# A change to a kernel

A Trainium2 kernel in raw Bass. Each change is traced through the code before it is run; then its result is given, and at the end why.

## The inputs

From the reference program:

~~~python
D_MODEL = 1024
BATCH = 1
SEQ = 1024
DEPTH = 1
ATT_HEADS = 4
ATT_QK_DIM = D_MODEL // 16
ATT_V_DIM = 2 * ATT_QK_DIM
ATT_WIDTH = ATT_HEADS * ATT_V_DIM
Q_COLS = ATT_HEADS * 2 * ATT_QK_DIM
Q_BLOCK = 128
LRU_WIDTH = D_MODEL // 4
LRU_BLOCKS = 4
LRU_BLOCK_DIM = LRU_WIDTH // LRU_BLOCKS
LRU_CONV = 4
LRU_C = 8.0
CONV_WIDTH = D_MODEL // 4
CONV_KERNEL = 31
COL_WIDTHS = (Q_COLS, Q_COLS, ATT_WIDTH, LRU_WIDTH, LRU_WIDTH, CONV_WIDTH, CONV_WIDTH)
IN_COLS = sum(COL_WIDTHS)
SPLIT_POINTS = tuple(sum(COL_WIDTHS[:i + 1]) for i in range(len(COL_WIDTHS) - 1))
V_START = 2 * Q_COLS
V_END = V_START + ATT_WIDTH
D_MIX = ATT_WIDTH + LRU_WIDTH + CONV_WIDTH
N_EXPERTS = 32
TOP_K = 4
D_EXPERT = D_MODEL
SWIGLU_LIMIT = 7.0
SWIGLU_ALPHA = 1.702
MOE_BLOCK = 128
LN_EPS = 1e-5
kernel_name = "hymba_style_diffattn_rglru_conformer_moe_deepnorm"
~~~

The reference program's inputs, by name, type and shape:

~~~text
x: float32 [1, 1024, 1024]
ln_in_g: float32 [1024]
ln_in_b: float32 [1024]
w_in: float32 [1, 1024, 2560]
lam_q1: float32 [1, 64]
lam_k1: float32 [1, 64]
lam_q2: float32 [1, 64]
lam_k2: float32 [1, 64]
subln_g: float32 [1, 128]
lru_conv_w: float32 [1, 4, 256]
lru_conv_b: float32 [1, 256]
lru_wa: float32 [1, 4, 64, 64]
lru_ba: float32 [1, 256]
lru_wx: float32 [1, 4, 64, 64]
lru_bx: float32 [1, 256]
lru_lambda: float32 [1, 256]
cf_conv_w: float32 [1, 31, 256]
cf_conv_b: float32 [1, 256]
cf_ln_g: float32 [1, 256]
cf_ln_b: float32 [1, 256]
w_out: float32 [1, 1024, 1024]
ln1_g: float32 [1, 1024]
ln1_b: float32 [1, 1024]
router_w: float32 [1, 1024, 32]
router_b: float32 [1, 32]
moe_w1: float32 [1, 32, 1024, 2048]
moe_b1: float32 [1, 32, 2048]
moe_w2: float32 [1, 32, 1024, 1024]
moe_b2: float32 [1, 32, 1024]
ln2_g: float32 [1, 1024]
ln2_b: float32 [1, 1024]
~~~

## The kernel

This version passes the check below. Parts that the changes do not touch are left out, as marked.

~~~python
import math
from contextlib import ExitStack
import concourse.bass as bass
from concourse import mybir
F32 = mybir.dt.float32
F32R = mybir.dt.float32r
F16 = mybir.dt.float16
BF16 = mybir.dt.bfloat16
I32 = mybir.dt.int32
U32 = mybir.dt.uint32
ALU = mybir.AluOpType
ACT = mybir.ActivationFunctionType
AX = mybir.AxisListType
P = 128
D = 1024
S = 1024
KT = D // P
TT = S // P
HALF = 512
EPS = 1e-5
ALPHA = 2.0 ** 0.25
HEADS = 4
DK = D // 16
# ... lines 24 to 28 left out
GROUP = D // 4
CT = GROUP // P
LRU_TAPS, CF_TAPS = 4, 31
LRU_C = 8.0
EXPERTS = 32
TOP_K = 4
LIMIT = 7.0
SWIGLU_ALPHA = 1.702
CAP = 256
# ... lines 38 to 44 stand in the diff
TILES = (1, 2)
BIG = 1 << 20
IN_PIECES = ["cf_a", "cf_b", "lru_x", "lru_y", "v0", "v1", "q0", "q1", "k0", "k1"]
IN_COLUMN = {"q0": 0, "q1": 256, "k0": 512, "k1": 768, "v0": 1024, "v1": 1280,
             "lru_x": 1536, "lru_y": 1792, "cf_a": 2048, "cf_b": 2304}
FRONT_SLOTS = 4
# ... lines 51 to 60 stand in the diff
    jobs += [(("mean", h), "dve") for h in range(2)]
    jobs += [(("v", t), "act") for t in (4, 5)]
    jobs += [(("gate", 0, w, h), "act") for w in ("a", "x") for h in range(2)]
    jobs += [(("v", t), "act") for t in (6, 7)]
    jobs += [(("var", h), "act") for h in range(2)]
    jobs += [(("in", "q0", c, h), "act") for c in range(CT) for h in range(2)]
    jobs += [(("gate", 1, w, h), "act") for w in ("a", "x") for h in range(2)]
    jobs += [(("in", p, c, h), "act") for p in ("q1", "k0", "k1") for c in range(CT) for h in range(2)]
    units = [(h, q) for h in range(HEADS) for q in range(TT)]
    for u, (h, q) in enumerate(units):
        jobs += [(("pT", h, q, g), "act") for g in range(q // 4 + 1)]
        if u:
            jobs += [(("o",) + units[u - 1], "dve")]
    jobs += [(("o",) + units[-1], "dve")]
    jobs += [(("oT", h, g), "act") for h in range(HEADS) for g in range(2)]
    for t in range(TT + 1):
        if t < TT:
            jobs += [(("mix", t, c), "dve") for c in range(2)]
        if t:
            jobs += [(("h1T", t - 1, g), "act") for g in range(2)] + [(("logit", t - 1), "dve")]
    jobs += [("rank", "dve")]
    return jobs
def hybrid_layer(nc, x, ln_in_g, ln_in_b, w_in, lam_q1, lam_k1, lam_q2, lam_k2, subln_g,
                 lru_conv_w, lru_conv_b, lru_wa, lru_ba, lru_wx, lru_bx, lru_lambda,
                 cf_conv_w, cf_conv_b, cf_ln_g, cf_ln_b, w_out, ln1_g, ln1_b,
                 router_w, router_b, moe_w1, moe_b1, moe_w2, moe_b2, ln2_g, ln2_b, out):
# ... lines 87 to 89 left out
    for engine in ("act", "dve"):
# ... lines 91 to 94 left out
    h1_rows = nc.dram_tensor("h1_rows", [S, D], F32).ap()
    b1_parts = nc.dram_tensor("b1_parts", [EXPERTS, 2, 2 * D], F32).ap()
    b2_parts = nc.dram_tensor("b2_parts", [EXPERTS, 2, D], F32).ap()
    y_rows = nc.dram_tensor("y_rows", [S * TOP_K + CAP, D], F32).ap()
    x_tiles = x[0].rearrange("(t p) d -> p t d", p=P)
    out_tiles = out[0].rearrange("(t p) d -> p t d", p=P)
    h1_tiles = h1_rows.rearrange("(t p) d -> p t d", p=P)
# ... lines 102 to 106 left out
    with ctx:
# ... lines 108 to 112 left out
        def sem(name):
            return ctx.enter_context(nc.semaphore(name))
        ring = sb("ring", [P, PIECES, KT * PIECE])
        h_res = sb("h_res", [P, TT, D])
        big = sb("big", [P, KT, S])
        scr = sb("scr", [P, 4, S])
        cfb = sb("cfb", [P, CT, S])
        lrx = sb("lrx", [P, CT, S])
        def slot(s):
            return ring[:, s, :].rearrange("p (k n) -> p k n", k=KT)
        x_in = ring[:, 6:10, :].rearrange("p s (t d) -> p (s t) d", d=D)
        b1_rows = ring[0:EXPERTS, 10, :]
        b2_rows = ring[0:EXPERTS, 11, D:2 * D]
        chan_rows = ring[0:CHAN_ROWS, 11, 0:GROUP]
        dpar_rows = ring[0:2 * KT + 1, 11, GROUP:GROUP + P]
        lam_in = ring[:, 11, HALF:HALF + 4 * DK].rearrange("p (a n) -> p a n", a=4)
        qT = ring[:, 6:8, :].rearrange("p s (h t) -> p (s h) t", h=2)
        kT = ring[:, 8:10, :].rearrange("p s (h t) -> p (s h) t", h=2)
        v = ring[:, 10:12, :].rearrange("p s (t n) -> p (s t) n", n=HALF)
        lry = ring[:, 4, :].rearrange("p (i s) -> p i s", i=CT)
        cfa = ring[:, 5, :].rearrange("p (i s) -> p i s", i=CT)
        pT = ring[:, 5, :].rearrange("p (b k q) -> p b k q", b=2, k=TT)
        hT = big
# ... lines 136 to 138 left out
        xc, ga, gx, mul = (scr[:, i, :] for i in range(4))
        alibi = scr[:, 2, :]
        h1T = big[:, 4, :].rearrange("p (k q) -> p k q", k=KT)
# ... lines 142 to 147 left out
        def alias(name, base, base_name, first, shape):
            row = 4 * math.prod(base.shape[2:])
            return nc.alloc_sbuf_tensor_at(name, shape, F32R, offset=at[base_name] + first * row)
        high = alias("high", ring, "ring", 4, [P, SPLIT, HK, HALF])
        low = alias("low", ring, "ring", 8, [P, SPLIT, HK, HALF])
# ... lines 153 to 162 stand in the diff
        lin = scr[:, 3, :].rearrange("p (t n) -> p t n", t=2)
        pick = scr[:, 2, :].bitcast(F16).rearrange("p (t s) -> p t s", t=TT)
        y_got = big[:, :, :].rearrange("p (b k) s -> p b k s", b=2)
        ident = sb("ident", [P, P])
        eps_t = sb("eps_t", [P, 1])
        pad = sb("pad", [P, 16])
        chan_mean = sb("chan_mean", [P, P])
        before = sb("before", [P, P], BF16)
        ones = sb("ones", [P, P], BF16)
        chan = sb("chan", [P, CT, CHAN_ROWS])
        dpar = sb("dpar", [P, 2 * KT + 1])
        ones_r = sb("ones_r", [P, P], F32R)
        gate_w = sb("gate_w", [P, 2, CT, P])
        router = sb("router", [P, KT, EXPERTS])
        router_bias = sb("router_bias", [P, EXPERTS])
        lam_s = sb("lam_s", [P, 8])
        soft = sb("soft", [P, 6, CT])
        decay = sb("decay", [P, 2, CT])
# ... lines 181 to 221 left out
        iota_g = sb("iota_g", [P, TABLE])
        iota_s = sb("iota_s", [P, CAP], F16)
        token_at = sb("token_at", [P, 2], I32)
        ps = ctx.enter_context(nc.psum_tensor("ps", [P, 8, HALF], F32))
# ... lines 226 to 231 stand in the diff
        w_loaded = [sem(f"w_loaded{i}") for i in range(FRONT_SLOTS)]
        raw_loaded = [sem(f"raw_loaded{i}") for i in range(RAW)]
        norm_loaded = [sem(f"norm_loaded{i}") for i in range(3)]
        const_ready = sem("const_ready")
# ... lines 236 to 257 left out
        soft_s = sem("soft_s")
        lam_s1 = sem("lam_s1")
# ... lines 260 to 274 left out
        h1_stored = sem("h1_stored")
# ... lines 276 to 278 left out
        alpha_ready = sem("alpha_ready")
# ... lines 280 to 287 left out
        high_ready = sem("high_ready")
        low_by_dve = sem("low_by_dve")
        low_by_pool = sem("low_by_pool")
# ... lines 291 to 302 left out
        b1_high = sem("b1_high")
# ... lines 304 to 306 left out
        ones_r_ready = sem("ones_r_ready")
# ... lines 308 to 315 left out
        def by_tiles(eng, left, body):
            with eng.If(left < P + 1):
                body(TILES[0])
            with eng.Else():
                body(TILES[1])
# ... lines 321 to 341 stand in the diff
            eng.wait_ge(job_full, NUMBER[name] + 1)
        def was_read(eng, name):
            eng.wait_ge(read_by[READER[name]], ORDINAL[name] + 1)
        @block.sync
        def _(sp):
            def w_in_piece(i):
                name = IN_PIECES[i]
                if i >= FRONT_SLOTS:
                    full(sp, LAST_USE[IN_PIECES[i - FRONT_SLOTS]])
                c = IN_COLUMN[name]
                sp.dma_start(slot(i % FRONT_SLOTS), w_in_v[:, :, c:c + PIECE]).then_inc(w_loaded[i % FRONT_SLOTS], 16)
            for i in range(4):
                sp.dma_start(x_in[:, 2 * i:2 * i + 2, :], x_tiles[:, 2 * i:2 * i + 2, :]).then_inc(x_loaded[i], 16)
            for i in range(len(IN_PIECES)):
                w_in_piece(i)
                if i == 1:
                    sp.dma_start(norm_rows[:, 0, :], ln_in_g.partition_broadcast(P)).then_inc(norm_loaded[0], 16)
                    sp.dma_start(norm_rows[:, 1, :], ln_in_b.partition_broadcast(P)).then_inc(norm_loaded[0], 16)
            for i in range(4):
                last = max(n for n in range(len(IN_PIECES)) if n % FRONT_SLOTS == i)
                full(sp, LAST_USE[IN_PIECES[last]])
                sp.dma_start(slot(i), w_out_v[:, :, i * PIECE:(i + 1) * PIECE]).then_inc(w_loaded[i], 16)
            full(sp, ("o",) + UNITS[-1])
            sp.wait_ge(score_read, 2 * len(UNITS))
            sp.dma_start(norm_rows[:, 0, :], ln1_g[0].partition_broadcast(P)).then_inc(norm_loaded[1], 16)
            sp.dma_start(norm_rows[:, 1, :], ln1_b[0].partition_broadcast(P)).then_inc(norm_loaded[1], 16)
            def expert_piece(e, n):
                p = n % PIECES
                if p < 8:
                    c, kh = (p // 2 % 2) * D + (p // 4) * HALF, p % 2
                    src = w1_v[e, :, HK * kh:HK * (kh + 1), c:c + HALF]
                else:
                    c, kh = (p % 2) * HALF, (p - 8) // 2
# ... lines 375 to 400 stand in the diff
            sp.wait_ge(out_stored, 16 * TT)
            sp.wait_ge(h1_stored, 16 * TT)
        @block.gpsimd
        def _(pool):
# ... lines 405 to 409 left out
            step(nc.gpsimd.memset(ident[:, :], 0.0))
            nc.gpsimd.affine_select(out=ident[:, :], in_=ident[:, :], compare_op=ALU.not_equal, fill=1.0,
                                    base=0, pattern=[[-1, P]], channel_multiplier=1).then_inc(const_ready, 1)
            step(nc.gpsimd.memset(gate_w[:, :, :, :], 0.0))
            for w, src in enumerate((lru_wa, lru_wx)):
                for i in range(CT):
                    for b in range(2):
                        pool.dma_start(gate_w[64 * b:64 * b + 64, w, i, 64 * b:64 * b + 64],
                                       src[0, 2 * i + b]).then_inc(gate_w_loaded, 16)
            nc.gpsimd.memset(chan_mean[:, :], 1.0 / GROUP)
            nc.gpsimd.memset(ones_t[:, :], 1.0)
            step(nc.gpsimd.memset(ones[:, :], 1.0))
            nc.gpsimd.affine_select(out=before[:, :], in_=ones[:, :], compare_op=ALU.is_gt, fill=0.0,
# ... lines 423 to 429 left out
            nc.gpsimd.iota(token_no[:, :], pattern=[[P, TT]], base=0, channel_multiplier=1,
                           allow_small_or_imprecise_dtypes=True).then_inc(const_ready, 1)
            pool.wait_ge(b1_high, 1)
            nc.gpsimd.tensor_tensor(b1_split[1], b1_rows, b1_split[0].bitcast(F32), ALU.subtract)
            nc.gpsimd.tensor_tensor(b2_split[1], b2_rows, b2_split[0].bitcast(F32), ALU.subtract).then_inc(b1_low, 1)
            pool.wait_ge(norm_loaded[0], 32)
            full(pool, ("hT", 1, KT - 1))
            for t in range(TT):
                step(nc.gpsimd.tensor_tensor(h_res[:, t, :], h_res[:, t, :], norm_rows[:, 0, :], ALU.mult))
                nc.gpsimd.tensor_tensor(h_res[:, t, :], h_res[:, t, :], norm_rows[:, 1, :],
                                        ALU.add).then_inc(h_rows_ready, 1)
# ... lines 441 to 461 left out
            pool.wait_ge(h1_stored, 16 * TT)
# ... lines 463 to 472 left out
            total = pool.value_load(ends_i[0:1, EXPERTS - 1:EXPERTS], min_val=EXPERTS, max_val=MAX_BLOCKS)
            with pool.Fori(0, total) as g:
# ... lines 475 to 487 left out
                pool.wait_ge(piece_done, g * PIECES + 7)
# ... lines 489 to 494 left out
            pool.wait_ge(xT_read, total * 2 + 2)
            pool.wait_ge(x_got, total * 32 + 32)
            pool.wait_ge(bias_loaded[0], total * 16 + 16)
            pool.wait_ge(y_stored, total * 32 + 32)
# ... lines 499 to 507 left out
        @block.scalar
        def _(act):
            n = [0]
            def step(ins):
# ... lines 512 to 526 stand in the diff
            for dst, src in loads:
                act.dma_start(dst, src).then_inc(params_loaded, 16)
            def finish(ins, name):
                ins.then_inc(read_by["act"], 1)
            act.wait_ge(eps_ready, 1)
            for hf in range(2):
                act.wait_ge(mean_ready, hf + 1)
                nc.scalar.activation(std[:, 4 * hf:4 * hf + 4], mv[:, 4 * hf:4 * hf + 4, 1], ACT.Sqrt,
                                     bias=eps_t[:, 0:1]).then_inc(std_ready, 1)
                act.wait_ge(norm_ready, hf + 1)
# ... lines 537 to 544 stand in the diff
            step(nc.scalar.mul(gain_o[:, :], dpar[:, 2 * KT:2 * KT + 1], 1.0 - LAM_INIT))
            def hT_read(hf, k):
# ... lines 547 to 565 stand in the diff
                full(act, name)
                if p == "cf_a":
                    finish(nc.scalar.copy(cfa[:, c, cols], bank(name)), name)
                elif p == "cf_b":
                    finish(nc.scalar.activation(cfb[:, c, cols], bank(name), ACT.Sigmoid), name)
                elif p == "lru_x":
                    finish(nc.scalar.copy(lrx[:, c, cols], bank(name)), name)
                elif p == "lru_y":
                    finish(nc.scalar.activation(lry[:, c, cols], bank(name), ACT.Gelu_apprx_tanh), name)
                else:
                    dst = qT if p[0] == "q" else kT
                    if (p, c, h) == ("q0", 0, 0):
                        act.wait_ge(b1_stored, 64)
                    finish(nc.scalar.copy(dst[:, 2 * int(p[1]) + c, cols], bank(name)), name)
            def v_read(t):
                full(act, ("v", t))
                finish(nc.scalar.copy(v[:, t, :], bank(("v", t))), None)
            def gate_read(i):
                for w, dst, row in (("a", ga, ROW_BA), ("x", gx, ROW_BX)):
                    for h in range(2):
                        full(act, ("gate", i, w, h))
                        if i and w == "a" and not h:
                            act.wait_ge(lru_ready, i)
                        finish(nc.scalar.activation(dst[:, h * HALF:(h + 1) * HALF], bank(("gate", i, w, h)),
                                                    ACT.Sigmoid, bias=chan[:, i, row:row + 1]), None)
# ... lines 591 to 593 left out
                step(nc.scalar.activation(mul, ga, ACT.Exp, scale=decay[:, 1, i:i + 1]))
                nc.scalar.activation(ga, ga, ACT.Exp, scale=decay[:, 0, i:i + 1]).then_inc(decays, 1)
                act.wait_ge(one_minus, i + 1)
                nc.scalar.activation(mul, mul, ACT.Sqrt).then_inc(root, 1)
            for p in ("cf_a", "cf_b"):
                for c in range(CT):
# ... lines 600 to 605 stand in the diff
            for p in ("lru_x", "lru_y"):
                for c in range(CT):
                    for h in range(2):
                        in_read(p, c, h)
            act.wait_ge(b1_low, 1)
            for i in range(2):
                act.dma_start(b1_parts[:, i, :], b1_split[i].bitcast(F32)).then_inc(b1_stored, 16)
                act.dma_start(b2_parts[:, i, :], b2_split[i].bitcast(F32)).then_inc(b1_stored, 16)
# ... lines 614 to 616 left out
            for h in range(2):
                was_read(act, ("mean", h))
                nc.scalar.activation(cfa[:, :, h * HALF:(h + 1) * HALF], cfb[:, :, h * HALF:(h + 1) * HALF],
# ... lines 620 to 622 left out
            for h in range(2):
                if not h:
                    full(act, ("var", 1))
                finish(nc.scalar.activation(cfa[:, 0, h * HALF:(h + 1) * HALF], bank(("var", h)), ACT.Sqrt,
                                            bias=eps_t[:, 0:1]), None)
            for c in range(CT):
# ... lines 629 to 632 left out
            for i in range(CT):
                nc.scalar.activation(cfb[:, i, :], cfb[:, i, :], ACT.Silu, bias=chan[:, i, ROW_CF_BETA:ROW_CF_BETA + 1],
                                     scale=chan[:, i, ROW_CF_G:ROW_CF_G + 1]).then_inc(cf_ready, 1)
            for p in ("q1", "k0", "k1"):
                for c in range(CT):
                    for h in range(2):
                        in_read(p, c, h)
            def exps(u):
                h, q = UNITS[u]
                act.wait_ge(top_ready, u + 1)
                for c in range(2):
                    m = maps[:, u % 2, c, 0:(q + 1) * P]
                    nc.scalar.activation(m, m, ACT.Exp, bias=ntop[:, u % 2, c:c + 1], scale=SCALE,
                                         accum_out=mass[:, u % 2, c:c + 1]).then_inc(exp_ready, 1)
            def map_read(u):
                h, q = UNITS[u]
                for g in range(q // 4 + 1):
                    k = min(4, q + 1 - 4 * g)
                    full(act, ("pT", h, q, g))
                    finish(nc.scalar.copy(pT[:, u % 2, 4 * g:4 * g + k, :],
                                          bank(("pT", h, q, g))[:, 0:k * P].rearrange("p (k q) -> p k q", q=P)), None)
# ... lines 654 to 660 left out
            for h in range(HEADS):
                for g in range(2):
                    full(act, ("oT", h, g))
                    finish(nc.scalar.activation(oT[:, h, g * HALF:(g + 1) * HALF], bank(("oT", h, g)), ACT.Copy,
                                                scale=gain_o[:, 0:1]), None)
            def h1T_read(t):
                for g in range(2):
                    full(act, ("h1T", t, g))
                    finish(nc.scalar.copy(h1T[:, 4 * g:4 * g + 4, :],
                                          bank(("h1T", t, g)).rearrange("p (k q) -> p k q", q=P)), None)
            for t in range(TT):
# ... lines 672 to 675 left out
                act.wait_ge(mix_norm, t + 1)
                nc.scalar.activation(h_res[:, t, :], h_res[:, t, :], ACT.Identity, bias=shift[:, t:t + 1],
                                     scale=inv[:, t:t + 1]).then_inc(mix_normed, 1)
            h1T_read(TT - 1)
            def split_high(g, n):
# ... lines 681 to 704 stand in the diff
                left = act.value_load(left_i[0:1, bass.ds(g, 1)], min_val=-BIG, max_val=BIG)
                row = act.value_load(row_i[0:1, bass.ds(g, 1)], min_val=0, max_val=S * TOP_K)
                def body(tiles):
                    def sigmoid(c):
                        act.wait_ge(hidden_read, g * 4 + (2 * c + 1))
# ... lines 710 to 713 left out
                    def aT_read_high(c):
                        act.wait_ge(aT_full, g * 2 + (c + 1))
                        dst = act_high[:, HK * c:HK * (c + 1), 0:tiles * P].rearrange("p k (t n) -> p t k n", n=P)
                        src = ps[:, 4 + 2 * c:4 + 2 * c + tiles, :].rearrange("p t (k n) -> p t k n", n=P)
                        nc.scalar.copy(dst, src).then_inc(aT_high_ready, 1)
                    def y_take(c):
                        act.wait_ge(piece_done, g * PIECES + (11 + c))
                        nc.scalar.copy(y_out[:, 0:tiles, c * HALF:(c + 1) * HALF],
                                       ps[:, 2 * c:2 * c + tiles, :]).then_inc(y_read, 1)
                    split_high(g, 4)
                    split_high(g, 5)
                    sigmoid(0)
                    split_high(g, 6)
                    split_high(g, 7)
                    split_high(g, 8)
                    split_high(g, 9)
                    aT_read_high(0)
                    sigmoid(1)
                    split_high(g, 10)
                    split_high(g, 11)
                    for th in range(2):
                        xT_read_high(g + 1, th)
                    split_high(g, 12)
                    aT_read_high(1)
                    split_high(g, 13)
                    act.wait_ge(y_stored, g * 32 + 32)
                    y_take(0)
                    split_high(g, 14)
                    y_take(1)
                    split_high(g, 15)
                    act.wait_ge(y_read, g * 2 + 4)
                    if tiles > 1:
                        act.dma_start(y_rows[bass.ds(row + P, P), :], y_out[:, 1, :]).then_inc(y_stored, 16)
                    else:
                        act.sem_inc(y_stored, 16)
# ... lines 749 to 754 stand in the diff
                nc.scalar.activation(h_res[:, t, :], h_res[:, t, :], ACT.Identity, bias=shift[:, t:t + 1],
                                     scale=inv[:, t:t + 1]).then_inc(fin_normed, 1)
        @block.vector
        def _(dve):
# ... lines 759 to 768 left out
            def finish(ins):
                ins.then_inc(read_by["dve"], 1)
            V.memset(eps_t[:, :], EPS).then_inc(eps_ready, 1)
            def row_stats(src, t):
                for c in range(2):
                    mark(V.bn_stats(stats[:, t % 2, 6 * c:6 * c + 6], src[:, c * HALF:(c + 1) * HALF]))
# ... lines 775 to 779 left out
            for hf in range(2):
                for t in range(4 * hf, 4 * hf + 4):
                    dve.wait_ge(x_loaded[t // 2], 16)
                    last = row_stats(x_in[:, t, :], t)
                    if t % 4 < 3:
                        mark(last)
                    else:
                        last.then_inc(mean_ready, 1)
# ... lines 788 to 793 stand in the diff
                                             scale=1.0, scalar=0.0, op0=ALU.mult, op1=ALU.add,
                                             accum_out=lam_s[:, i:i + 1])
                if i:
# ... lines 797 to 803 stand in the diff
            V.tensor_tensor(soft[:, 0, :], lam_c, soft[:, 4, :], ALU.min).then_inc(soft_s, 1)
            dve.wait_ge(soft_s, 2)
            V.tensor_scalar(soft[:, 2, :], soft[:, 1, :], 1.0, None, ALU.add).then_inc(soft_s, 1)
            dve.wait_ge(soft_s, 4)
            step(V.tensor_scalar(soft[:, 5, :], soft[:, 2, :], -1.0, 1e-30, ALU.add, ALU.max))
            step(V.reciprocal(soft[:, 5, :], soft[:, 5, :]))
            step(V.tensor_tensor(soft[:, 5, :], soft[:, 5, :], soft[:, 3, :], ALU.mult))
            step(V.scalar_tensor_tensor(soft[:, 2, :], soft[:, 2, :], 1.0, soft[:, 5, :], ALU.is_equal, ALU.add))
            step(V.tensor_tensor(soft[:, 2, :], soft[:, 2, :], soft[:, 1, :], ALU.mult))
            step(V.scalar_tensor_tensor(soft[:, 2, :], soft[:, 4, :], 0.0, soft[:, 2, :], ALU.max, ALU.add))
            V.tensor_scalar(decay[:, 0, :], soft[:, 2, :], -LRU_C, None, ALU.mult)
            V.tensor_scalar(decay[:, 1, :], soft[:, 2, :], -2.0 * LRU_C, None, ALU.mult).then_inc(decay_ready, 1)
            dve.wait_ge(lam_s1, 2)
# ... lines 817 to 829 stand in the diff
            settle()
            def tap(out_t, in_t, i, row, back, first_bias=None):
                w = chan[:, i, row:row + 1]
                if first_bias is not None:
                    return V.tensor_scalar(out_t, in_t, w, chan[:, i, first_bias:first_bias + 1], ALU.mult, ALU.add)
                return V.scalar_tensor_tensor(out_t[:, back:], in_t[:, :S - back], w, out_t[:, back:], ALU.mult, ALU.add)
            for j in range(CF_TAPS):
                for i in range(CT):
# ... lines 838 to 850 left out
            def lru(i):
                dve.wait_ge(decays, i + 1)
                step(V.tensor_scalar(mul, mul, -1.0, 1.0, ALU.mult, ALU.add))
                V.tensor_scalar(mul, mul, 1e-30, None, ALU.max).then_inc(one_minus, 1)
                step(V.tensor_tensor(gx, gx, xc, ALU.mult))
                dve.wait_ge(root, i + 1)
                step(V.tensor_tensor(gx, gx, mul, ALU.mult))
                step(V.tensor_tensor_scan(lrx[:, i, :], ga, gx, 0.0, ALU.mult, ALU.add))
                V.tensor_tensor(lrx[:, i, :], lrx[:, i, :], lry[:, i, :], ALU.mult).then_inc(lru_ready, 1)
            was_read(dve, ("in", "lru_y", 1, 1))
            dve.wait_ge(h_rows_ready, TT)
            lru_conv(0)
            for h in range(2):
                full(dve, ("mean", h))
                cols = slice(h * HALF, (h + 1) * HALF)
                mark(V.tensor_tensor(cfb[:, 0, cols], cfb[:, 0, cols], bank(("mean", h)), ALU.subtract))
# ... lines 867 to 892 left out
            def combine(u):
# ... lines 894 to 899 left out
                V.scalar_tensor_tensor(maps[:, u % 2, 0, 0:nk], maps[:, u % 2, 1, 0:nk], coef[:, u % 2, :],
                                       maps[:, u % 2, 0, 0:nk], ALU.mult, ALU.add).then_inc(map_ready, 1)
            def o_read(u):
# ... lines 903 to 907 left out
                V.tensor_tensor_reduce(out=sq_out[:, :], in0=o, in1=o, scale=1.0, scalar=0.0, op0=ALU.mult,
                                       op1=ALU.add, accum_out=o_sq[:, u:u + 1]).then_inc(o_ready, 1)
# ... lines 910 to 924 left out
            def mix_read(t):
# ... lines 926 to 931 left out
                row_stats(h_res[:, t, :], t).then_inc(mix_mean, 1)
# ... lines 933 to 938 left out
                V.tensor_tensor(h_res[:, t, :], h_res[:, t, :], norm_rows[:, 1, :], ALU.add).then_inc(h1_ready, 1)
# ... lines 940 to 954 left out
            def pick_block(g, expert):
                own = rank_of[:, bass.ds(expert, 1), :].rearrange("p e t -> p (e t)")
                V.tensor_scalar(rank_now[:, :], own, offset_f[:, bass.ds(g, 1)], None, ALU.add).then_inc(rank_step, 1)
# ... lines 958 to 1032 left out
            dve.wait_ge(low_by_dve, 3)
            total = dve.value_load(ends_i[0:1, EXPERTS - 1:EXPERTS], min_val=EXPERTS, max_val=MAX_BLOCKS)
            with dve.Fori(0, total) as g:
                left = dve.value_load(left_i[0:1, bass.ds(g, 1)], min_val=-BIG, max_val=BIG)
                after = dve.value_load(expert_i[0:1, bass.ds(g + 1, 1)], min_val=0, max_val=EXPERTS - 1)
                def body(tiles):
                    def clip(c, part):
                        dve.wait_ge(piece_done, g * PIECES + (4 * c + 2 * part + 2))
                        dst = (glu, lin)[part]
                        V.tensor_scalar(dst[:, 0:tiles, :], ps[:, 2 * part:2 * part + tiles, :], LIMIT,
                                        -LIMIT if part else None, ALU.min,
                                        ALU.max if part else ALU.bypass).then_inc(hidden_read, 1)
                    def product(c):
# ... lines 1046 to 1050 left out
                        V.scalar_tensor_tensor(lin[:, 0:tiles, :], lin[:, 0:tiles, :], 1.0, sig[:, 0:tiles, :],
                                               ALU.add, ALU.mult).then_inc(act_rows, 1)
                    def aT_read_low(c):
                        dve.wait_ge(aT_high_ready, g * 2 + (c + 1))
                        part = act_low[:, HK * c:HK * (c + 1), 0:tiles * P].rearrange("p k (t n) -> p t k n", n=P)
                        src = ps[:, 4 + 2 * c:4 + 2 * c + tiles, :].rearrange("p t (k n) -> p t k n", n=P)
                        rounded = act_high[:, HK * c:HK * (c + 1), 0:tiles * P].bitcast(F32)\
                            .rearrange("p k (t n) -> p t k n", n=P)
                        V.tensor_tensor(part, src, rounded, ALU.subtract).then_inc(aT_read, 1)
# ... lines 1060 to 1072 left out
                    split_low(dve, V, g, 10)
                    xT_read_low(g + 1)
                    split_low(dve, V, g, 12)
                    aT_read_low(1)
                    split_low(dve, V, g, 13)
# ... lines 1078 to 1086 stand in the diff
                                                    h_res[:, t, :], ALU.mult, ALU.add))
                    row_stats(h_res[:, t, :], t).then_inc(summed, 1)
                    dve.wait_ge(summed, t + 1)
                    dve.wait_ge(fin_std, t + 1)
                    norm_terms(t, t + 1).then_inc(fin_norm, 1)
                if t:
                    dve.wait_ge(fin_normed, t)
                    step(V.tensor_tensor(h_res[:, t - 1, :], h_res[:, t - 1, :], norm_rows[:, 0, :], ALU.mult))
                    V.tensor_tensor(h_res[:, t - 1, :], h_res[:, t - 1, :], norm_rows[:, 1, :], ALU.add).then_inc(out_ready, 1)
        @block.tensor
        def _(pe):
            T = nc.tensor
            def begin(name):
                if NUMBER[name] >= 4:
                    was_read(pe, JOBS[NUMBER[name] - 4][0])
# ... lines 1102 to 1112 stand in the diff
                    begin(("hT", hf, k))
                    for t in range(4):
                        if not k:
                            pe.wait_ge(normed, 4 * hf + t + 1)
                        last = T.transpose(bank(("hT", hf, k))[:, t * P:(t + 1) * P],
                                           h_res[:, 4 * hf + t, k * P:(k + 1) * P], ident[:, :])
                    end(last)
# ... lines 1120 to 1123 left out
            def in_write(p, c, h):
                name = ("in", p, c, h)
                w = loaded(p)
                begin(name)
                for k in range(KT):
                    last = T.matmul(bank(name), w[:, k, c * P:(c + 1) * P], hT[:, k, h * HALF:(h + 1) * HALF],
                                    start=k == 0, stop=k == KT - 1)
                end(last)
            def v_write(t):
                begin(("v", t))
                for c in range(2):
                    w = loaded(f"v{c}")
                    for k in range(KT):
                        last = T.matmul(bank(("v", t))[:, c * PIECE:(c + 1) * PIECE], hT[:, k, t * P:(t + 1) * P],
                                        w[:, k, :], start=k == 0, stop=k == KT - 1)
                end(last)
            def gate_write(i):
                pe.wait_ge(gate_w_loaded, 16 * 2 * CT * 2)
                pe.wait_ge(xc_ready, i + 1)
                for w, wn in enumerate(("a", "x")):
                    for h in range(2):
                        begin(("gate", i, wn, h))
                        end(T.matmul(bank(("gate", i, wn, h)), gate_w[:, w, i, :], xc[:, h * HALF:(h + 1) * HALF],
                                     start=True, stop=True))
            def channel_sum(kind, src):
                for h in range(2):
                    begin((kind, h))
                    if kind == "var":
                        pe.wait_ge(squared, h + 1)
                    for i in range(CT):
                        last = T.matmul(bank((kind, h)), chan_mean[:, :], src[:, i, h * HALF:(h + 1) * HALF],
                                        start=i == 0, stop=i == CT - 1)
                    end(last)
            hT_write(0)
            was_read(pe, ("hT", 0, KT - 1))
            was_read(pe, ("hT", 0, KT - 2))
            for p in ("cf_a", "cf_b"):
                for c in range(CT):
                    in_write(p, c, 0)
# ... lines 1163 to 1168 stand in the diff
            for p in ("lru_x", "lru_y"):
                for c in range(CT):
                    for h in range(2):
                        in_write(p, c, h)
            for t in range(4):
                v_write(t)
            pe.wait_ge(const_ready, 2)
# ... lines 1176 to 1183 left out
            for c in range(CT):
# ... lines 1185 to 1187 left out
            for p in ("q1", "k0", "k1"):
                for c in range(CT):
                    for h in range(2):
                        in_write(p, c, h)
            def scores(u):
                h, q = UNITS[u]
                for c in range(2):
                    if u:
                        pe.wait_ge(score_read, 2 * (u - 1) + c + 1)
                    for b in range(q // 4 + 1):
                        nk = min(HALF, (q + 1) * P - b * HALF)
                        last = T.matmul(ps[:, 2 * c + b, 0:nk], qT[DK * c:DK * (c + 1), h, q * P:(q + 1) * P],
                                        kT[DK * c:DK * (c + 1), h, b * HALF:b * HALF + nk], start=True, stop=True)
# ... lines 1201 to 1236 left out
            def mix_write(t):
                for c in range(2):
                    begin(("mix", t, c))
                    for i in (2 * c, 2 * c + 1):
                        if not t:
                            pe.wait_ge(w_loaded[i], BEFORE[i])
                        for k in range(KT):
                            src = oT[:, k, :] if k < 4 else lrx[:, k - 4, :] if k < 6 else cfb[:, k - 6, :]
# ... lines 1245 to 1262 left out
            pe.wait_ge(cf_ready, CT)
            pe.wait_ge(lru_ready, CT)
# ... lines 1265 to 1271 left out
            for t in range(TT + 1):
                dst = bank("rank")[:, t * EXPERTS:(t + 1) * EXPERTS]
# ... lines 1274 to 1295 left out
            pe.wait_ge(ones_r_ready, 1)
            pe.wait_ge(tables_ready, 1)
            total = pe.value_load(ends_i[0:1, EXPERTS - 1:EXPERTS], min_val=EXPERTS, max_val=MAX_BLOCKS)
            with pe.Fori(0, total) as g:
                left = pe.value_load(left_i[0:1, bass.ds(g, 1)], min_val=-BIG, max_val=BIG)
                def body(tiles):
                    def piece(p):
# ... lines 1303 to 1315 left out
                        for t in range(tiles):
                            dst = ps[:, 2 * part + t, :]
# ... lines 1318 to 1379 left out
~~~

## The check

Each version is built for the chip and then run in the instruction-level simulator with its race detector on. The run must end, and the outputs must be finite and agree with the reference within bounds. A version can fail by a data race, a semaphore race, a deadlock, NaN or inf, wrong values, a read of memory that it has not written, or a refusal by the build. The simulator fills memory that was never written with NaN and refuses most reads of bytes that still belong to an earlier tile.

## Change 1, to the kernel above

~~~diff
--- before.py
+++ after.py
@@ -38,7 +38,8 @@
 PIECE = 256
 HK = KT // 2
 PIECES = 12
-RAW = 3
+RAW = 6
+POOL_TURN = 3
 SPLIT = 4
 MAX_BLOCKS = (S * TOP_K + EXPERTS * CAP) // CAP
 TABLE = MAX_BLOCKS + 1
@@ -51,10 +52,10 @@
 ROW_LRU_W, ROW_LRU_B, ROW_BA, ROW_BX, ROW_LAMBDA = 0, 4, 5, 6, 7
 ROW_CF_W, ROW_CF_B, ROW_CF_G, ROW_CF_BETA, CHAN_ROWS = 8, 39, 40, 41, 42
 def evacuation_jobs():
-    jobs = [("chan", "act"), ("dpar", "act")]
+    jobs = [("dpar", "act")]
     jobs += [(("hT", 0, k), "act" if k % 2 else "dve") for k in range(KT)]
     jobs += [(("in", p, c, 0), "act") for p in ("cf_a", "cf_b") for c in range(CT)]
-    jobs += [(("hT", 1, k), "act" if k % 2 else "dve") for k in range(KT)]
+    jobs += [(("hT", 1, k), "act" if k % 2 else "dve") for k in range(KT)] + [("chan", "act")]
     jobs += [(("in", p, c, 1), "act") for p in ("cf_a", "cf_b") for c in range(CT)]
     jobs += [(("in", p, c, h), "act") for p in ("lru_x", "lru_y") for c in range(CT) for h in range(2)]
     jobs += [(("v", t), "act") for t in range(4)]
@@ -153,10 +154,11 @@
         xT_high, xT_low, act_high, act_low = (
             alias(name, big, "big", 2 * i, [P, KT, CAP]) for i, name in enumerate(("xT_high", "xT_low", "act_high", "act_low")))
         bias_now = alias("bias_now", cfb, "cfb", 0, [P, 2, 2, HALF])
-        raw = ring[:, 0:RAW, :].rearrange("p s (k n) -> p s k n", k=HK)
+        raw = [ring[:, i, :].rearrange("p (k n) -> p k n", k=HK) for i in range(3)] + \
+            [h_res[:, 2 * i:2 * i + 2, :].rearrange("p a (b n) -> p (a b) n", n=HALF) for i in range(3)]
         b1_split = [low[0:EXPERTS, i].rearrange("p k n -> p (k n)") for i in range(2)]
         b2_split = [high[0:EXPERTS, 2].rearrange("p k n -> p (k n)")[:, i * D:(i + 1) * D] for i in range(2)]
-        x_rows = ring[:, RAW, :].rearrange("p (t d) -> p t d", d=D)
+        x_rows = ring[:, 3, :].rearrange("p (t d) -> p t d", d=D)
         y_out = lrx
         glu = scr[:, 0, :].rearrange("p (t n) -> p t n", t=2)
         sig = scr[:, 1, :].rearrange("p (t n) -> p t n", t=2)
@@ -226,6 +228,7 @@
         def bank(name):
             return ps[:, 4 + NUMBER[name] % 4, :]
         x_loaded = [sem(f"x_loaded{i}") for i in range(4)]
+        dpar_loaded = sem("dpar_loaded")
         params_loaded = sem("params_loaded")
         gate_w_loaded = sem("gate_w_loaded")
         gather_go = sem("gather_go")
@@ -321,21 +324,21 @@
         LAST_USE = {p: ("v", TT - 1) if p[0] == "v" else ("in", p, CT - 1, 1) for p in IN_PIECES}
         USES = [sum(n % FRONT_SLOTS == i for n in range(len(IN_PIECES))) for i in range(FRONT_SLOTS)]
         BEFORE = [16 * (uses + 1) for uses in USES]
-        PARAM_LOADS = 16 * 20
+        PARAM_LOADS = 16 * 17
         def by_pool(n):
-            return n % RAW == RAW - 1
+            return n % POOL_TURN == POOL_TURN - 1
         def raw_count(g, n):
             return g * (16 * PIECES // RAW) + 16 * (n // RAW + 1)
         def high_count(g, n):
             return g * PIECES + (n + 1)
         def wait_low(eng, g, n):
             if by_pool(n):
-                eng.wait_ge(low_by_pool, g * (PIECES // RAW) + (n // RAW + 1))
+                eng.wait_ge(low_by_pool, g * (PIECES // POOL_TURN) + (n // POOL_TURN + 1))
             else:
-                eng.wait_ge(low_by_dve, g * (2 * PIECES // RAW) + (2 * (n // RAW) + n % RAW + 1))
+                eng.wait_ge(low_by_dve, g * (2 * PIECES // POOL_TURN) + (2 * (n // POOL_TURN) + n % POOL_TURN + 1))
         def split_low(eng, ops, g, n):
             eng.wait_ge(high_ready, high_count(g, n))
-            ops.tensor_tensor(low[:, n % SPLIT], raw[:, n % RAW], high[:, n % SPLIT].bitcast(F32),
+            ops.tensor_tensor(low[:, n % SPLIT], raw[n % RAW], high[:, n % SPLIT].bitcast(F32),
                               ALU.subtract).then_inc(low_by_pool if by_pool(n) else low_by_dve, 1)
         block = ctx.enter_context(nc.Block())
         def full(eng, name):
@@ -375,26 +378,32 @@
                     src = w2_v[e, :, HK * kh:HK * (kh + 1), c:c + HALF]
                 if not isinstance(e, int):
                     src = src.rearrange("a p k n -> (a p) k n")
-                sp.dma_start(raw[:, n % RAW], src).then_inc(raw_loaded[n % RAW], 16)
+                sp.dma_start(raw[n % RAW], src).then_inc(raw_loaded[n % RAW], 16)
             for t in range(TT):
                 sp.wait_ge(h1_ready, t + 1)
                 sp.dma_start(h1_tiles[:, t, :], h_res[:, t, :]).then_inc(h1_stored, 16)
             full(sp, ("mix", TT - 1, 1))
-            for n in range(RAW):
+            for n in range(3):
                 expert_piece(0, n)
-            wait_low(sp, 0, 0)
-            expert_piece(0, RAW)
+            sp.wait_ge(h1_stored, 16 * TT)
+            full(sp, ("h1T", TT - 1, 1))
+            for n in range(3, RAW):
+                expert_piece(0, n)
             sp.wait_ge(tables_ready, 1)
             total = sp.value_load(ends_i[0:1, EXPERTS - 1:EXPERTS], min_val=EXPERTS, max_val=MAX_BLOCKS)
             with sp.Fori(0, total) as g:
                 now = sp.value_load(expert_i[0:1, bass.ds(g, 1)], min_val=0, max_val=EXPERTS - 1)
                 after = sp.value_load(expert_i[0:1, bass.ds(g + 1, 1)], min_val=0, max_val=EXPERTS - 1)
-                for n in range(RAW + 1, RAW + 1 + PIECES):
+                for n in range(RAW, RAW + PIECES):
                     wait_low(sp, g, n - RAW)
                     expert_piece(bass.ds(now if n < PIECES else after, 1), n)
             sp.wait_ge(y_stored, total * 32 + 32)
             sp.dma_start(norm_rows[:, 0, :], ln2_g[0].partition_broadcast(P)).then_inc(norm_loaded[2], 16)
             sp.dma_start(norm_rows[:, 1, :], ln2_b[0].partition_broadcast(P)).then_inc(norm_loaded[2], 16)
+            for i in range(4):
+                if i < 3:
+                    sp.wait_ge(raw_loaded[3 + i], total * 32 + 16)
+                sp.dma_start(h_res[:, 2 * i:2 * i + 2, :], h1_tiles[:, 2 * i:2 * i + 2, :]).then_inc(x_loaded[i], 16)
             for t in range(TT):
                 sp.wait_ge(out_ready, t + 1)
                 sp.dma_start(out_tiles[:, t, :], h_res[:, t, :]).then_inc(out_stored, 16)
@@ -512,15 +521,17 @@
                 n[0] += 1
                 ins.then_inc(act_step, 1)
                 act.wait_ge(act_step, n[0])
+            for dst, src in ((dpar_rows[0:KT, :], ln_in_g.rearrange("(k p) -> k p", p=P)),
+                             (dpar_rows[KT:2 * KT, :], ln_in_b.rearrange("(k p) -> k p", p=P)),
+                             (dpar_rows[2 * KT:2 * KT + 1, :], subln_g)):
+                act.dma_start(dst, src).then_inc(dpar_loaded, 16)
             loads = [
                 (chan_rows[ROW_LRU_W:ROW_LRU_W + LRU_TAPS, :], lru_conv_w[0]), (chan_rows[ROW_LRU_B:ROW_LRU_B + 1, :], lru_conv_b),
                 (chan_rows[ROW_BA:ROW_BA + 1, :], lru_ba), (chan_rows[ROW_BX:ROW_BX + 1, :], lru_bx),
                 (chan_rows[ROW_LAMBDA:ROW_LAMBDA + 1, :], lru_lambda),
                 (chan_rows[ROW_CF_W:ROW_CF_W + CF_TAPS, :], cf_conv_w[0]), (chan_rows[ROW_CF_B:ROW_CF_B + 1, :], cf_conv_b),
                 (chan_rows[ROW_CF_G:ROW_CF_G + 1, :], cf_ln_g), (chan_rows[ROW_CF_BETA:ROW_CF_BETA + 1, :], cf_ln_b),
-                (dpar_rows[0:KT, :], ln_in_g.rearrange("(k p) -> k p", p=P)),
-                (dpar_rows[KT:2 * KT, :], ln_in_b.rearrange("(k p) -> k p", p=P)),
-                (dpar_rows[2 * KT:2 * KT + 1, :], subln_g), (b1_rows, moe_b1[0]), (b2_rows, moe_b2[0]),
+                (b1_rows, moe_b1[0]), (b2_rows, moe_b2[0]),
                 (router[:, :, :], router_w[0].rearrange("(k p) e -> p k e", p=P)),
                 (router_bias[:, :], router_b[0].partition_broadcast(P)),
             ] + [(lam_in[:, i, :], a[0].partition_broadcast(P)) for i, a in enumerate((lam_q1, lam_k1, lam_q2, lam_k2))]
@@ -537,8 +548,6 @@
                 for t in range(4 * hf, 4 * hf + 4):
                     nc.scalar.activation(h_res[:, t, :], x_in[:, t, :], ACT.Identity, bias=shift[:, t:t + 1],
                                          scale=inv[:, t:t + 1]).then_inc(normed, 1)
-            full(act, "chan")
-            finish(nc.scalar.copy(chan[:, :, :], bank("chan")[:, 0:CT * CHAN_ROWS].rearrange("p (i r) -> p i r", i=CT)), "chan")
             full(act, "dpar")
             finish(nc.scalar.copy(dpar[:, :], bank("dpar")[:, 0:2 * KT + 1]), "dpar")
             act.wait_ge(read_by["act"], ORDINAL["dpar"] + 1)
@@ -547,19 +556,8 @@
                 full(act, ("hT", hf, k))
                 finish(nc.scalar.activation(hT[:, k, hf * HALF:(hf + 1) * HALF], bank(("hT", hf, k)), ACT.Identity,
                                             bias=dpar[:, KT + k:KT + k + 1], scale=dpar[:, k:k + 1]), None)
-            lam_c = chan[:, :, ROW_LAMBDA]
-            act.wait_ge(soft_s, 1)
-            nc.scalar.activation(soft[:, 1, :], soft[:, 0, :], ACT.Exp).then_inc(soft_s, 1)
-            act.wait_ge(soft_s, 3)
-            nc.scalar.activation(soft[:, 3, :], soft[:, 2, :], ACT.Ln).then_inc(soft_s, 1)
-            act.wait_ge(lam_s1, 1)
-            nc.scalar.activation(lam_s[:, 2:4], lam_s[:, 0:2], ACT.Exp).then_inc(lam_s1, 1)
             for k in range(1, KT, 2):
                 hT_read(0, k)
-            nc.scalar.copy(b1_split[0], b1_rows)
-            nc.scalar.copy(b2_split[0], b2_rows).then_inc(b1_high, 1)
-            act.wait_ge(const_ready, 2)
-            nc.scalar.copy(ones_r[0:2, :], ones[0:2, :]).then_inc(ones_r_ready, 1)
             def in_read(p, c, h):
                 name = ("in", p, c, h)
                 cols = slice(h * HALF, (h + 1) * HALF)
@@ -600,6 +598,20 @@
                     in_read(p, c, 0)
             for k in range(1, KT, 2):
                 hT_read(1, k)
+            full(act, "chan")
+            finish(nc.scalar.copy(chan[:, :, :], bank("chan")[:, 0:CT * CHAN_ROWS].rearrange("p (i r) -> p i r", i=CT)), "chan")
+            act.wait_ge(params_loaded, PARAM_LOADS)
+            lam_c = chan[:, :, ROW_LAMBDA]
+            act.wait_ge(soft_s, 1)
+            nc.scalar.activation(soft[:, 1, :], soft[:, 0, :], ACT.Exp).then_inc(soft_s, 1)
+            act.wait_ge(soft_s, 3)
+            nc.scalar.activation(soft[:, 3, :], soft[:, 2, :], ACT.Ln).then_inc(soft_s, 1)
+            act.wait_ge(lam_s1, 1)
+            nc.scalar.activation(lam_s[:, 2:4], lam_s[:, 0:2], ACT.Exp).then_inc(lam_s1, 1)
+            nc.scalar.copy(b1_split[0], b1_rows)
+            nc.scalar.copy(b2_split[0], b2_rows).then_inc(b1_high, 1)
+            act.wait_ge(const_ready, 2)
+            nc.scalar.copy(ones_r[0:2, :], ones[0:2, :]).then_inc(ones_r_ready, 1)
             for p in ("cf_a", "cf_b"):
                 for c in range(CT):
                     in_read(p, c, 1)
@@ -681,24 +693,21 @@
                 act.wait_ge(raw_loaded[n % RAW], raw_count(g, n))
                 if n >= SPLIT:
                     act.wait_ge(piece_done, g * PIECES + (n - SPLIT + 1))
-                nc.scalar.copy(high[:, n % SPLIT], raw[:, n % RAW]).then_inc(high_ready, 1)
+                nc.scalar.copy(high[:, n % SPLIT], raw[n % RAW]).then_inc(high_ready, 1)
             def xT_read_high(g, th):
                 act.wait_ge(xT_full, g * 2 + (th + 1))
                 nc.scalar.copy(xT_high[:, :, th * P:(th + 1) * P],
                                ps[:, 4 + 2 * th:6 + 2 * th, :].rearrange("p b (k n) -> p (b k) n", n=P))\
                     .then_inc(xT_high_ready, 1)
-            for n in range(RAW):
+            for n in range(3):
                 split_high(0, n)
             act.wait_ge(gate_diff, 1)
             nc.scalar.activation(gates[:, :, :], gates[:, :, :], ACT.Exp).then_inc(gate_exp, 1)
             nc.scalar.copy(pad[:, 3:4], eps_t[:, :]).then_inc(y_read, 2)
             nc.scalar.copy(pad[:, 4:5], eps_t[:, :]).then_inc(y_stored, 32)
-            split_high(0, RAW)
+            split_high(0, 3)
             for th in range(2):
                 xT_read_high(0, th)
-            act.wait_ge(h1_stored, 16 * TT)
-            for t in range(TT):
-                nc.scalar.mul(h_res[:, t, :], h_res[:, t, :], ALPHA).then_inc(alpha_ready, 1)
             act.wait_ge(tables_ready, 1)
             total = act.value_load(ends_i[0:1, EXPERTS - 1:EXPERTS], min_val=EXPERTS, max_val=MAX_BLOCKS)
             with act.Fori(0, total) as g:
@@ -749,6 +758,9 @@
                     act.dma_start(y_rows[bass.ds(row, P), :], y_out[:, 0, :]).then_inc(y_stored, 16)
                 by_tiles(act, left, body)
             for t in range(TT):
+                act.wait_ge(x_loaded[t // 2], 32)
+                nc.scalar.mul(h_res[:, t, :], h_res[:, t, :], ALPHA).then_inc(alpha_ready, 1)
+            for t in range(TT):
                 act.wait_ge(summed, t + 1)
                 nc.scalar.activation(std[:, t:t + 1], mv[:, t, 1:2], ACT.Sqrt, bias=eps_t[:, 0:1]).then_inc(fin_std, 1)
                 act.wait_ge(fin_norm, t + 1)
@@ -788,6 +800,14 @@
                 dve.wait_ge(mean_ready, hf + 1)
                 dve.wait_ge(std_ready, hf + 1)
                 norm_terms(4 * hf, 4 * hf + 4).then_inc(norm_ready, 1)
+            was_read(dve, "dpar")
+            def hT_read(hf, k):
+                full(dve, ("hT", hf, k))
+                finish(V.tensor_scalar(hT[:, k, hf * HALF:(hf + 1) * HALF], bank(("hT", hf, k)),
+                                       dpar[:, k:k + 1], dpar[:, KT + k:KT + k + 1], ALU.mult, ALU.add))
+            for hf in range(2):
+                for k in range(0, KT, 2):
+                    hT_read(hf, k)
             dve.wait_ge(params_loaded, PARAM_LOADS)
             for i in range(2):
                 ins = V.tensor_tensor_reduce(out=sq_out[:, 0:DK], in0=lam_in[:, 2 * i, :], in1=lam_in[:, 2 * i + 1, :],
@@ -797,7 +817,6 @@
                     ins.then_inc(lam_s1, 1)
                 else:
                     step(ins)
-            was_read(dve, "dpar")
             was_read(dve, "chan")
             lam_c = chan[:, :, ROW_LAMBDA]
             step(V.tensor_scalar(soft[:, 4, :], lam_c, -1.0, None, ALU.mult))
@@ -817,13 +836,6 @@
             step(V.tensor_tensor(lam_s[:, 4:5], lam_s[:, 3:4], lam_s[:, 2:3], ALU.subtract))
             step(V.tensor_scalar(lam_s[:, 5:6], lam_s[:, 4:5], -LAM_INIT, None, ALU.add))
             neg_lam = lam_s[:, 5:6]
-            def hT_read(hf, k):
-                full(dve, ("hT", hf, k))
-                finish(V.tensor_scalar(hT[:, k, hf * HALF:(hf + 1) * HALF], bank(("hT", hf, k)),
-                                       dpar[:, k:k + 1], dpar[:, KT + k:KT + k + 1], ALU.mult, ALU.add))
-            for hf in range(2):
-                for k in range(0, KT, 2):
-                    hT_read(hf, k)
             was_read(dve, ("in", "cf_b", 1, 1))
             for i in range(CT):
                 mark(V.tensor_tensor(cfa[:, i, :], cfa[:, i, :], cfb[:, i, :], ALU.mult))
@@ -1078,9 +1090,9 @@
                     split_low(dve, V, g, 15)
                 by_tiles(dve, left, body)
             dve.wait_ge(norm_loaded[2], 32)
-            dve.wait_ge(alpha_ready, TT)
             for t in range(TT + 1):
                 if t < TT:
+                    dve.wait_ge(alpha_ready, t + 1)
                     for k in range(TOP_K):
                         dve.wait_ge(got[4 * (t % 2) + k], 16 * (t // 2 + 1))
                         step(V.scalar_tensor_tensor(h_res[:, t, :], y_got[:, t % 2, k, :], gates[:, t, k:k + 1],
@@ -1102,11 +1114,7 @@
             def end(ins):
                 ins.then_inc(job_full, 1)
             pe.wait_ge(const_ready, 1)
-            pe.wait_ge(params_loaded, PARAM_LOADS)
-            for i in range(CT):
-                last = T.transpose(bank("chan")[:, i * CHAN_ROWS:(i + 1) * CHAN_ROWS], chan_rows[:, i * P:(i + 1) * P],
-                                   ident[0:CHAN_ROWS, 0:CHAN_ROWS])
-            end(last)
+            pe.wait_ge(dpar_loaded, 48)
             end(T.transpose(bank("dpar")[:, 0:2 * KT + 1], dpar_rows, ident[0:2 * KT + 1, 0:2 * KT + 1]))
             def hT_write(hf):
                 for k in range(KT):
@@ -1163,6 +1171,12 @@
             hT_write(1)
             was_read(pe, ("hT", 1, KT - 1))
             was_read(pe, ("hT", 1, KT - 2))
+            pe.wait_ge(params_loaded, PARAM_LOADS)
+            begin("chan")
+            for i in range(CT):
+                last = T.transpose(bank("chan")[:, i * CHAN_ROWS:(i + 1) * CHAN_ROWS], chan_rows[:, i * P:(i + 1) * P],
+                                   ident[0:CHAN_ROWS, 0:CHAN_ROWS])
+            end(last)
             for p in ("cf_a", "cf_b"):
                 for c in range(CT):
                     in_write(p, c, 1)
~~~

### Trace

1. The hunks, in order.
- `RAW` 3→6 and `POOL_TURN = 3`: the staging slot count is separated from the pool turn.
- Job list: "chan" moves behind the second `hT` group, so bank numbers shift.
- `raw`: slots 0..2 stay in ring 0..2; slots 3..5 become `h_res` tiles 0-1, 2-3, 4-5. `x_rows` stays in ring 3.
- New semaphore `dpar_loaded`; `PARAM_LOADS` 20→17 loads; low counts use `POOL_TURN`.
- SP: prefetch of six pieces, loop over n = 6..17, then a reload of `h_res` from `h1_tiles` on `x_loaded`.
- ACT: dpar loads first; chan copy, soft, lam and b1 work later; alpha scaling moves behind the expert loop.
- DVE: `hT_read` moves before lam/soft; `alpha_ready` is waited per tile.
- PE: dpar transpose behind `dpar_loaded`; chan transpose behind `hT_write(1)`.

2. Parameter counts. The remaining `loads` are 9 chan rows, 2 bias blocks, 2 router loads and 4 lambda loads: 17, matching `16 * 17`. The three dpar loads give 48, matching `pe.wait_ge(dpar_loaded, 48)`. Both waits ask for the full sum, which the Trainium skill's DMA page requires before data may be read. Closed.

3. Front order. The jobs are dpar 0, hT0 1-8, in(h0) 9-12, hT1 13-20, chan 21, in(h1) 22-25. PE issues in that order, and `begin("chan")` waits for job 17 to be read. ACT reads dpar, odd hT0, in h0, odd hT1, chan, in h1, so its ordinals agree. DVE reads only hT jobs here, even k, with `was_read(dve, "dpar")` in front.
Can the later chan block a cycle? DVE finishes both hT halves before `was_read(dve, "chan")`. PE needs those DVE reads before chan, and ACT needs only `full("chan")`. ACT then waits `soft_s` 1, which DVE raises after chan is read, and `lam_s1` 1, raised earlier. No cycle.

4. Does delaying `b1_high` stall something? Pool waits `b1_high` before normalising `h_res`. ACT reaches it after chan and soft, neither of which needs pool's later work. DVE waits `h_rows_ready` only after `lru_y`. ACT waits `b1_low` after the `lru_y` reads. No loop is formed. The b1 split writes ring 8, 9 and 6, over `x_in`; ACT itself has consumed `x_in` by then, and the DVE statistics were ordered by `mean_ready`. `b1_rows` is guarded by the new `act.wait_ge(params_loaded, PARAM_LOADS)`.

5. Views. `h_res[:, 2i:2i+2, :]` is [128, 2, 1024]; `"p a (b n) -> p (a b) n"` with n=512 gives [128, 4, 512], the same as `[P, HK, HALF]`. Slot 5 ends at tile 5. The dtype is F32 on both sides, so the SP DMA does not cast. SBUF allocation does not grow.

6. First fill of slots 3..5. Who still uses `h_res` then? The h1 stores are covered by `sp.wait_ge(h1_stored, 16 * TT)`. The h1T transposes by PE are covered by `full(sp, ("h1T", TT - 1, 1))`. DVE's last write precedes `h1_ready`. The alpha multiply is gone from this place. Pieces 3..5 land on free bytes.

7. Load counts. `raw_count(g, n)` = 32g + 16(n//6 + 1). At g=0: n=3 gives 16; n=6 gives 32; n=12 gives 48. At g=1, n=4 gives 48: slot 4 has had pieces 4, 10 and 16, three loads. Correct. In the last iteration g=total-1, n=15 gives 32(total-1)+48 = 32·total+16. Each slot receives 1+2·total loads, the same number as `raw_loaded[3 + i], total * 32 + 16`.

8. Slot reuse inside the loop. Piece n waits `wait_low(sp, g, n - RAW)`, with n-6 running 0..11. Low counts: n=0 DVE 8g+1; n=1, 8g+2; n=2 pool 4g+1; n=3 DVE 8g+3; n=11 pool 4g+4. Every low split waits for the high split of its piece, so both reads of the slot are complete. In iteration g+1, piece 9 into slot 3 waits for low of that iteration's piece 3, which is piece 15 of iteration g. Good for every iteration that has a successor. `dve.wait_ge(low_by_dve, 3)` matches pieces 0, 1 and 3.
Can the prefetch deadlock? `split_high(g, 12)` needs piece 12, whose load waits for no low of g beyond 6. No.

9. The last iteration, g = total-1. SP's waits there end at low 11. Pieces 12..17 are loaded but the successor never runs. Which are still read? ACT runs `split_high(g, 12)` to `split_high(g, 15)`, and DVE runs `split_low(dve, V, g, 15)` as its last body line (15%3=0, so DVE). Piece 15 uses slot 15%6=3, that is `h_res[:, 0:2, :]`. Pieces 16 and 17 have no reader in the loop, so slots 4 and 5 have only DMA writes, ordered by `raw_loaded`.
Question: what makes SP's reload of `h_res[:, 0:2, :]` wait for the two reads of piece 15?

10. SP's waits after the loop are `y_stored, total * 32 + 32` and `raw_loaded[3], total * 32 + 16`. The second says that piece 15 has landed, not that it was read. The first: ACT's final lines are `y_take(1)`, `split_high(g, 15)`, `act.wait_ge(y_read, g * 2 + 4)`, then the two stores. `y_read` starts at 2 and gains two per iteration from the `y_take` calls, so 2g+4 is met when `y_take(1)` ends, before `split_high(g, 15)` has finished. The stores are DMAs, so nothing printed makes their issue wait for that copy to complete.
DVE is stronger evidence. `split_low(g, 15)` waits `high_ready` 12g+16, then reads `raw[3]` and raises `low_by_dve` to 8g+11. No SP wait names that value, and no ACT wait between that split and the stores depends on it. `y_take` waits `piece_done` 12g+12 at most, and `split_high(g, 15)` waits that same 12g+12, so PE does not cover this low split either. DVE's following wait, `norm_loaded[2]`, is raised by SP and orders the wrong direction.

11. Could another path close it? The SP lines are all printed; the norm loads carry no wait. Left-out pool and PE lines cannot supply it, since SP waits only on semaphores raised by ACT stores or by its own loads, and ACT's lines around the stores are printed. By rough timing a 2048-element fp32 subtraction costs about 2.3 µs by the Vector page, following an ACT copy of about 2 µs, while two stores and the reload start proceed beside them. The order is not enforced and the margin is small. In the base kernel `h_res` held no staged weights, so this pair is new.

12. Remaining tail. The ACT multiply waits `x_loaded[t // 2], 32`, the second increment of each semaphore. DVE waits `alpha_ready, t + 1`, then updates tile t. Tiles 6-7 hold no staged data. `h1_tiles` was fully stored before by the `h1_stored` wait. These places hold.

13. Weighing. The front reordering, parameter counts and loop counts close. One fault remains: the reload DMA writes `h_res` tiles 0-1 while DVE's last `split_low(g, 15)`, and also ACT's `split_high(g, 15)`, may still read them. It exists for any routing, as the final iteration always runs. If the bytes were overwritten, only splits that nobody consumes would be wrong, so values would survive; the race detector is what should object. Forecast: a data race on `h_res` tiles 0-1.

Verdict before the run: it fails with a data race (chance of passing: 8 in 100).

### Result

The version failed with a data race.

~~~text
RaceCondition: Single-core race (core 0)
WRITE(h_res) without proper synchronization with prior op READ(h_res) which is DVE instruction #1416, but this WRITE is only synchronized with DVE instructions through #1414. The current op is SDMA packets on HWDGE queue of SP (qSPDynamicHW) engines 0,1,2,3,4,5,6,7,8,9,10,11,12,13,14,15 (#434 on engine 0).
Prior Instruction I-2740 : DVE TensorTensor wait:S[high_ready]>=R[DVE_tmp_2737] out=[dt.float32r@low_50_set+6144:[[8192, 128], [1, 2048]]] in=[dt.float32@h_res_set:[[8192, 128], [1, 2048]], dt.float32@high_49_set+6144:[[8192, 128], [1, 2048]]] op=AluOpType.subtract  update:S[low_by_dve]++1
Current Instruction I-273 :  SP DMACopy wait:S[raw_loaded3]>=R[SP_tmp_270] out=[dt.float32@h_res_set:[[8192, 128], [1024, 2], [1, 1024]]] in=[dt.float32@h1_rows_set:[[1024, 128], [131072, 2], [1, 1024]]] queue=qSPDynamicHW mode=Copy oob_is_err=True cce_op=AluOpType.bypass single_packet=False ant_dge_precooked=True  update:S[x_loaded0]+=16
~~~

## Trying a fix

Steps 9 to 11 found this fault. The READ, DVE #1416 (I-2740), is `split_low` of piece 15 from `raw[3]`; the WRITE, SP's I-273, reloads tiles 0-1 after `raw_loaded3` alone. SP needs that split's `low_by_dve` count, 8(total-1)+11 = 8·total+3.

~~~diff
--- before.py
+++ after.py
@@ -401,4 +401,5 @@
             sp.dma_start(norm_rows[:, 0, :], ln2_g[0].partition_broadcast(P)).then_inc(norm_loaded[2], 16)
             sp.dma_start(norm_rows[:, 1, :], ln2_b[0].partition_broadcast(P)).then_inc(norm_loaded[2], 16)
+            sp.wait_ge(low_by_dve, total * 8 + 3)
             for i in range(4):
                 if i < 3:
~~~

The last split raises `low_by_dve` to 3 + 8·total, so the wait is reachable and counts every increment. That split itself waits for the high copy of piece 15, so ACT's read is covered too. Pieces 16 and 17 have no reader and stay covered by `raw_loaded`. DVE reaches the count before it waits for the reload through `alpha_ready`, so no cycle forms. The remaining risk is a tail fault that the race hid; a pass is likely. Chance of passing: 91 in 100.

The patched version passed the check.

The pass confirms that the added wait orders the last read before the reload; the patched version was not run on a chip. It cures the fault. The cause's "after `raw_loaded3` alone" leaves out SP's earlier wait for `y_stored`, which does not cover the split. Given up is the overlap of that split with the reload of tiles 2-7, which queue behind the same wait though they need none of it.

## Why change 1 failed

The deciding rule comes from the message: a DMA's write must be synchronised with another engine's earlier read of its bytes, and a count for landed data says nothing of its readers. Before the change `raw` lay in ring slots 0 to 2 and `h_res` was not reloaded, so no such pair existed.

Piece 15 of the last trip is meant for a successor that never runs. A spoiled read would feed a dead `low` slot, and the reload's own bytes stay right, so on the printed lines only the checker objects.

The trace in hindsight. The trace's forecast was right, and steps 9 and 10 decided it. The message confirms the DVE pair; ACT's read in `split_high(g, 15)` is not named, so its race is likely only.

Step 10 is inexact in "then the two stores": with one tile, `act.sem_inc(y_stored, 16)` replaces one of them. Step 11 says SP waits on semaphores "raised by ACT stores or by its own loads"; `y_stored` is also raised by that `sem_inc` and by the priming copy's 32. Neither changes the finding.

Step 13's claim that no one consumes the split rests partly on left-out tensor-engine lines. The failing run settles the question in step 11 about another ordering path.

To carry over. When prefetch buffers are laid over a tensor that is reloaded after the loop, check the last trip's reads for a successor that never runs: the reload must be ordered after the final reader, for instance by a wait on its count, and not only after the loads' landing.
